# A change to a kernel

A Trainium2 kernel in raw Bass. Each change is traced through the code before it is run; then its result is given, and at the end why.

## The inputs

From the reference program:

~~~python
D_MODEL = 1024
BATCH = 1
SEQ = 256
DEPTH = 2
N_HEADS = 8
QK_NOPE_DIM = 128
QK_ROPE_DIM = 64
QK_DIM = QK_NOPE_DIM + QK_ROPE_DIM
V_HEAD_DIM = 128
Q_LORA_RANK = 384
KV_LORA_RANK = 256
ROPE_THETA = 10000.0
Q_BLOCK = 128
POOL_WINDOWS = (2, 4, 8, 16)
N_POOL_GROUPS = 4
POOL_GROUP_DIM = 128
POOL_DIM = N_POOL_GROUPS * POOL_GROUP_DIM
N_BRANCHES = 2
IN_DIM = POOL_DIM + Q_LORA_RANK + KV_LORA_RANK + QK_ROPE_DIM + N_BRANCHES * D_MODEL
SPLIT_POINTS = (POOL_DIM,
                POOL_DIM + Q_LORA_RANK,
                POOL_DIM + Q_LORA_RANK + KV_LORA_RANK,
                POOL_DIM + Q_LORA_RANK + KV_LORA_RANK + QK_ROPE_DIM)
D_FF = 2816
NORM_EPS = 1e-6
kernel_name = "macaron_gated_pool_mla_trunk"
_drawn_inputs = setup_inputs
def setup_inputs(seed: int = 0) -> dict:
    key = jax.random.key(seed)
    ks = jax.random.split(key, 24)
    f32 = jnp.float32
    def w(k, shape, fan_in):
        return jax.random.normal(k, shape, f32) * (fan_in ** -0.5)
    def gain(k, shape):
        return 1.0 + 0.02 * jax.random.normal(k, shape, f32)
    L, D = DEPTH, D_MODEL
    offsets = jax.random.randint(ks[1], (BATCH, 1), 0, 4096, dtype=jnp.int32)
    positions = offsets + jnp.arange(SEQ, dtype=jnp.int32)[None, :]
    return {
        "x": jax.random.normal(ks[0], (BATCH, SEQ, D), f32),
        "positions": positions,
        "norm_ffn1": gain(ks[2], (L, D)),
        "ffn1_up": w(ks[3], (L, D, 2 * D_FF), D),
        "ffn1_down": w(ks[4], (L, D_FF, D), D_FF),
        "norm_mix": gain(ks[5], (L, D)),
        "w_in": w(ks[6], (L, D, IN_DIM), D),
        "b_gate": 0.02 * jax.random.normal(ks[7], (L, N_BRANCHES * D), f32),
        "pool_maps": w(ks[8], (L, N_POOL_GROUPS, POOL_GROUP_DIM, POOL_GROUP_DIM), POOL_GROUP_DIM),
        "pool_scale": 1.0 + 0.1 * jax.random.normal(ks[9], (L, POOL_DIM), f32),
        "w_pool_proj": w(ks[10], (L, POOL_DIM, D), POOL_DIM),
        "q_latent_norm": gain(ks[11], (L, Q_LORA_RANK)),
        "w_uq": w(ks[12], (L, Q_LORA_RANK, N_HEADS * QK_DIM), Q_LORA_RANK),
        "kv_latent_norm": gain(ks[13], (L, KV_LORA_RANK)),
        "w_ukv": w(ks[14], (L, KV_LORA_RANK, N_HEADS * (QK_NOPE_DIM + V_HEAD_DIM)), KV_LORA_RANK),
        "w_attn_proj": w(ks[15], (L, N_HEADS * V_HEAD_DIM, D), N_HEADS * V_HEAD_DIM),
        "w_out": w(ks[16], (L, D, D), D),
        "norm_ffn2": gain(ks[17], (L, D)),
        "ffn2_up": w(ks[18], (L, D, 2 * D_FF), D),
        "ffn2_down": w(ks[19], (L, D_FF, D), D_FF),
        "final_norm": gain(ks[20], (D,)),
    }
def setup_inputs(seed=0):
    import zlib
    import numpy as np
    out = dict(_drawn_inputs(seed))
    spreads = {}
    factors = {'norm_ffn1': 4.667,
     'norm_mix': 4.07,
     'b_gate': 8.0,
     'q_latent_norm': 8.0,
     'kv_latent_norm': 8.0,
     'norm_ffn2': 5.67,
     'final_norm': 2.956}
    for name, (base, spread) in spreads.items():
        noise = np.random.default_rng([zlib.crc32(name.encode()), seed]).standard_normal(out[name].shape)
        drawn = base * np.exp(spread * noise) if base else spread * noise
        out[name] = __import__('jax').numpy.asarray(drawn.astype(out[name].dtype))
    for name, factor in factors.items():
        out[name] = (out[name] * factor).astype(out[name].dtype)
    return out
~~~

## The kernel

This version passes the check below. Parts that the changes do not touch are left out, as marked.

~~~python
import numpy as np
from contextlib import ExitStack
import concourse.bass as bass
from concourse import mybir
F32 = mybir.dt.float32
F32R = mybir.dt.float32r
I32 = mybir.dt.int32
ACT = mybir.ActivationFunctionType
ALU = mybir.AluOpType
AX = mybir.AxisListType
P = 128
S, D, DEPTH = 256, 1024, 2
TB = S // P
KD = D // P
HEADS, NOPE, ROPE, VD = 8, 128, 64, 128
QK = NOPE + ROPE
QR, KVR = 384, 256
WINDOWS = (2, 4, 8, 16)
PG = len(WINDOWS)
# ... lines 20 to 22 left out
EPS = 1e-6
THETA = 10000.0
SCALE = float(QK) ** -0.5
MASKED = -1e30
CH = 256
# ... lines 28 to 33 stand in the diff
C_POOL, C_Q, C_KV, C_GATE = 0, POOL, POOL + QR, POOL + QR + KVR + ROPE
KVW = KVR + ROPE
FFN_GROUPS = 3 * NCH
M_Q, M_KV, M_POOL, M_G0, M_G1, M_G2, M_MAPS, M_G3 = 0, 2, 4, 6, 8, 10, 12, 13
# ... lines 38 to 41 left out
MIX_GROUPS = M_WO + 4
MIX0 = FFN_GROUPS
FFN2_0 = FFN_GROUPS + MIX_GROUPS
GROUPS = 2 * FFN_GROUPS + MIX_GROUPS
# ... lines 46 to 55 left out
NORM_T_BANK = ((6, 7), (0, 2))
MERGE_T_BANK = ((6, 7), (3, 1))
def shape_constants():
    ident = np.eye(P, dtype=np.float32)
# ... lines 60 to 69 left out
    half = ROPE // 2
    freq = np.float32(THETA) ** (-np.arange(0, ROPE, 2, dtype=np.float32) / np.float32(ROPE))
    freq = freq.astype(np.float32)
    quarter = np.float32(np.pi / 2)
# ... lines 74 to 85 left out
class Event:
    def __init__(self, sem, per_layer, first=0):
        self.sem, self.per_layer, self.first = sem, per_layer, first
    def upto(self, layer, n):
        return layer * self.per_layer + (n + self.first)
def trunk(nc, x_in, positions, gains, ffn1_up, ffn1_down, w_in, b_gate, pool_maps, pool_scale,
          w_pool_proj, q_latent_norm, w_uq, kv_latent_norm, w_ukv, w_attn_proj, w_out,
          ffn2_up, ffn2_down, c_ident, c_causal, c_window, c_inv_count, c_rotary, out):
    with ExitStack() as ctx:
        def sb(name, shape, dt=F32):
            return ctx.enter_context(nc.sbuf_tensor(name, shape, dt))
        def sem(name):
            return ctx.enter_context(nc.semaphore(name))
        def event(name, per_layer, first=0):
            return Event(sem(name), per_layer, first)
        x = sb("x", [P, TB, D])
        xs = sb("xs", [P, TB, D])
        raw = sb("raw", [P, RING, GROUP])
        w_hi = sb("w_hi", [P, RING, GROUP], F32R)
        w_lo = sb("w_lo", [P, RING, GROUP], F32R)
        xT = sb("xT", [P, 2, KD, S], F32R)
        pair1 = sb("pair1", [P, 2, KD, S], F32R)
        small_T = sb("small_T", [P, 2, 4 * S], F32R)
# ... lines 109 to 114 left out
        ident = sb("ident", [P, P])
# ... lines 116 to 118 left out
        gain = sb("gain", [P, D])
# ... lines 120 to 123 left out
        stat = sb("stat", [P, 32])
        psum = ctx.enter_context(nc.psum_tensor("psum", [P, 8, N512], F32))
# ... lines 126 to 141 left out
        NSQ, NMS, NRS = 0, 2, 4
        LSQ, LMS, LRS = 6, 10, 14
        SMX, SNM, SSUM, SINV = 18, 22, 26, 28
        stat2 = sb("stat2", [P, 2, 16])
        half_neg, neg_one = sb("half_neg", [P, 2]), sb("neg_one", [P, 4])
# ... lines 147 to 154 left out
        causal_f = turns[:, 0:P]
        window_f = gates[:, 1, 2 * S:8 * S]
        square_junk = scores[:, :, :].rearrange("p a n -> p (a n)")[:, 0:D]
# ... lines 158 to 173 stand in the diff
        normed = [event(f"normed{h}", 3 * TB, TB) for h in range(2)]
        norm_tr = event("norm_tr", 3 * QUARTERS, QUARTERS)
        norm_hi = event("norm_hi", 3 * QUARTERS, QUARTERS)
        norm_lo = event("norm_lo", 3 * QUARTERS, QUARTERS)
        sq_done = event("sq_done", 3 * TB)
        ms_done = event("ms_done", 3 * TB)
        rstd_done = event("rstd_done", 3 * TB)
        gu_done = event("gu_done", 2 * NCH)
# ... lines 182 to 186 left out
        y_done = event("y_done", 3 + 2 + 3)
# ... lines 188 to 209 left out
        ups, downs = (ffn1_up, ffn2_up), (ffn1_down, ffn2_down)
        def blk(t):
            return slice(t * P, (t + 1) * P)
        def flat(v, i):
            return v[:, i].rearrange("p a n -> p (a n)")
        def products(eng, L, ev, i, t, g):
            if t == 0:
                eng.wait_ge(ev.sem, ev.upto(L, i + 1))
            else:
                eng.wait_ge(w_used.sem, w_used.upto(L, g + 1))
        def quarter(s, h, t):
            return QUARTERS * (s - 1) + TB * h + t + 1
        def normed_count(s, t):
            return TB * (s - 1) + t + 1
        def half(h):
            return slice(h * N512, (h + 1) * N512)
        def part_count(p, part):
            return PART_ORDER.index((p, part)) + 1
        def y_ready(eng, L, s, h, t):
            n = TB * h + t
            if s != 2:
                g = FFN_GROUPS if s == 1 else GROUPS
                if n == 3:
                    eng.wait_ge(w_used.sem, w_used.upto(L, g))
# ... lines 234 to 239 left out
        def tr_view(bank):
            return psum[:, bank, :].rearrange("p (k n) -> p k n", k=4)
# ... lines 242 to 273 left out
        def split_pieces(m):
# ... lines 275 to 284 left out
            def src(a, b):
# ... lines 286 to 293 left out
        def _(sp):
            def load(L, q, r, src, dst=None):
# ... lines 296 to 298 left out
                sp.wait_ge(w_lo_done.sem, w_lo_done.upto(L, RING * q + r + 1 - RING))
                sp.sem_inc(loads_begun, 1)
                sp.dma_start(dst, src).then_inc(raw_landed[r], 16)
            def load_up(L, f, q, r, j, a):
                src = ups[f][L, a * 4 * P:(a + 1) * 4 * P, :].rearrange("(k p) (u n) -> p k u n", p=P, u=2)
                dst = raw[:, r, :].rearrange("p (k u n) -> p k u n", k=4, u=2)
                load(L, q, r, src[:, :, 0, bass.ds(j * CH, CH)], dst[:, :, 0, :])
# ... lines 306 to 330 stand in the diff
                return pool.dma_start(dst, src.to_broadcast(list(dst.shape))).then_inc(landed, 16)
# ... lines 332 to 338 stand in the diff
                    pool.dma_start(pos_col_i[:, :], positions.rearrange("b (t p) -> p (b t)", p=P)).then_inc(pos_landed, 16)
                pool.dma_start(causal_f, c_causal).then_inc(const_landed, 16)
                pool.dma_start(window_f, c_window).then_inc(const_landed, 16)
# ... lines 342 to 344 left out
            def rsqrt(dst, src, width, done):
                return pool.tensor_tensor(dst, src, half_neg[:, 0:width], ALU.pow).then_inc(done.sem, 1)
            def norm_rsqrt(L, s):
                for t in range(TB):
                    pool.wait_ge(ms_done.sem, ms_done.upto(L, TB * s + t + 1))
                    rsqrt(stat[:, NRS + t:NRS + t + 1], stat[:, NMS + t:NMS + t + 1], 1, rstd_done)
# ... lines 351 to 362 left out
            def rotary_angles():
# ... lines 364 to 371 left out
                pool.wait_ge(ident_landed, 16)
# ... lines 373 to 386 left out
            def normalise(L, p):
                row, st = scores[:, p % 2, :], stat2[:, p % 2, :]
                pool.wait_ge(exp_done.sem, exp_done.upto(L, p + 1))
                pool.tensor_tensor(st[:, 12:16], st[:, 8:12], neg_one[:, :], ALU.pow).then_inc(inv_done.sem, 1)
# ... lines 391 to 395 left out
            def gained(h, t):
                pool.tensor_tensor(xs[:, t, half(h)], x[:, t, half(h)], gain[:, half(h)],
                                   ALU.mult).then_inc(normed[h].sem, 1)
            def second_half(L, s):
                pool.wait_ge(gain_landed, (L * 3 + s) * 16)
                for t in range(TB):
                    pool.wait_ge(x_ready.sem, x_ready.upto(L, quarter(s, 1, t)))
                    gained(1, t)
            def next_gain(L, s):
                for h in range(2):
                    pool.wait_ge(normed[h].sem, normed[h].upto(L, normed_count(s, TB - 1)))
                broadcast(gain[:, :], gains[bass.ds(L * 3 + s + 1, 1), :], gain_landed)
            pool.wait_ge(exponent_set, 2)
            def rest(L):
# ... lines 410 to 417 left out
                for i in range(2):
                    pool.wait_ge(lat_ms.sem, lat_ms.upto(L, i + 1))
                    rs = stat[:, LRS + 2 * i:LRS + 2 * i + 2]
                    rsqrt(rs, stat[:, LMS + 2 * i:LMS + 2 * i + 2], 2, lat_rstd)
                    pool.wait_ge(lat_rstd.sem, lat_rstd.upto(L, i + 1))
                    pool.tensor_tensor(rs, rs, stat[:, NRS:NRS + TB], ALU.mult).then_inc(lat_scale.sem, 1)
                for p in range(PAIRS):
                    normalise(L, p)
# ... lines 426 to 455 stand in the diff
                else:
                    r = m - MIX_GROUPS
                    split(L, FFN2_0 // RING, r, None, UPS[r] + 1)
            def high(L, after, n, dst, src, done):
                act.wait_ge(after.sem, after.upto(L, n))
                act.activation(dst, src, ACT.Copy).then_inc(done.sem, 1)
            def squares(L, s):
                for t in range(TB):
                    act.wait_ge(x_ready.sem, x_ready.upto(L, quarter(s, 1, t)))
                    if t:
# ... lines 466 to 475 stand in the diff
                if isinstance(j, int) and j == 0:
                    act.wait_ge(rstd_done.sem, rstd_done.upto(L, 2 * TB * f + TB))
                for t in range(TB):
                    products(act, L, gu_done, f * NCH + j, t, gu_group(f, j))
                    act.activation(silu_sb[:, t, :], psum[:, GU_BANK + t, 0:CH], ACT.Silu,
                                   scale=rstd(t)).then_inc(silu_done.sem, 1)
            def hidden(L, f, j):
                high(L, hid_tr, f * NCH + j + 1, small_T[:, 0, hid_cols(j)], psum[:, TR_BANK, :], hid_hi)
            def ffn(L, f):
                q0 = f * FFN2_0 // RING
# ... lines 486 to 488 left out
                with nc.scalar.Fori(1, NCH - 1) as j:
# ... lines 490 to 493 left out
                    split(L, q0 + j + 1, 0, None, u0 + j + 2)
                j = NCH - 1
                split(L, q0 + j, 1, None, (f + 1) * UPS[1])
                hidden(L, f, j - 1)
                split(L, q0 + j, 2, None, u2 + UPS[2])
# ... lines 499 to 504 stand in the diff
                    src = psum[:, 2 + part, :]
                    if part == QRO:
                        high(L, rope_done, p + 1, flat(pair(p, part), 0), src, part_hi)
                        continue
                    if part == VV and p >= 2:
                        act.wait_ge(pv_done.sem, pv_done.upto(L, p - 1))
                    part_products(act, L, p, part)
                    act.activation(flat(pair(p, part), 0), src, ACT.Copy).then_inc(part_hi.sem, 1)
            def softmax(L, p):
# ... lines 514 to 516 left out
                for i, (cols, bank) in enumerate(zip(ROWS, (6, 6, 7, 7))):
                    n = cols.stop - cols.start
                    src = psum[:, bank, (i % 2) * n:(i % 2 + 1) * n]
# ... lines 520 to 531 left out
            def latent_squares(L, i):
                done, m, bank, dst, n = ((q_done, M_Q, 4, qlat_s, QR), (kv_done, M_KV, 2, kvlat_s, KVR))[i]
                for t in range(TB):
                    products(act, L, done, 0, t, MIX0 + m + 1)
                    act.wait_ge(rstd_done.sem, rstd_done.upto(L, TB + t + 1))
                    c = LSQ + 2 * i + t
                    act.activation(dst[:, t, 0:n], psum[:, bank + t, 0:n], ACT.Square, scale=rstd(t),
                                   accum_out=stat[:, c:c + 1]).then_inc(lat_sq.sem, 1)
# ... lines 540 to 543 left out
            def mixer(L):
# ... lines 545 to 551 left out
                for t in range(TB):
                    products(act, L, xp_done, 0, t, MIX0 + M_POOL + 1)
                    act.activation(xpt[:, 0, t, :], psum[:, 6 + t, :], ACT.Copy, scale=rstd(t)).then_inc(xp_hi.sem, 1)
# ... lines 555 to 615 left out
                split_mix(L, 33)
                split_mix(L, 34)
                norm(L, 2, 0)
            def merge_norm(L, h):
# ... lines 620 to 637 stand in the diff
                norm(L, 1, 0)
                split_mix(L, 2)
                norm(L, 1, 1)
                squares(L, 1)
                mixer(L)
                split(L, FFN2_0 // RING, 2, None, UPS[2] + 1)
                norm(L, 2, 1)
# ... lines 645 to 651 stand in the diff
                return dve.scalar_tensor_tensor(out=dst, in0=a, scalar=c, in1=b, op0=ALU.mult, op1=ALU.add)
            def times(dst, a, b):
                return dve.tensor_tensor(dst, a, b, ALU.mult)
            def minus(dst, a, b):
                return dve.tensor_tensor(dst, a, b, ALU.subtract)
            def split(L, q, r, m=None):
                dve.wait_ge(w_hi_done.sem, w_hi_done.upto(L, RING * q + r + 1))
                for dst, src in split_pieces(m):
                    last = minus(dst(w_lo[:, r, :]), src(raw[:, r, :]), dst(w_hi[:, r, :].bitcast(F32)))
                last.then_inc(w_lo_done.sem, 1)
# ... lines 662 to 666 left out
            def low(L, high_done, n, dst, src, hi, done):
                dve.wait_ge(high_done.sem, high_done.upto(L, n))
                minus(dst, src, hi.bitcast(F32)).then_inc(done.sem, 1)
            def update(L, s, h, t):
                y_ready(dve, L, s, h, t)
                bank = 2 * t + h
                mul_add(x[:, t, half(h)], psum[:, bank, :], 1.0 if s == 2 else 0.5,
                        x[:, t, half(h)]).then_inc(x_ready.sem, 1)
                if h == 0:
                    dve.wait_ge(x_ready.sem, x_ready.upto(L, quarter(s, h, t)))
                    gained(t)
            def gained(t):
                times(xs[:, t, half(0)], x[:, t, half(0)], gain[:, half(0)]).then_inc(normed[0].sem, 1)
            def mean_squares(L, s):
                for t in range(TB):
                    dve.wait_ge(sq_done.sem, sq_done.upto(L, TB * s + t + 1))
                    dve.tensor_scalar(stat[:, NMS + t:NMS + t + 1], stat[:, NSQ + t:NSQ + t + 1], 1.0 / D, EPS,
                                      ALU.mult, ALU.add).then_inc(ms_done.sem, 1)
            def norm_low(L, s, h, t):
                low(L, norm_hi, quarter(s, h, t), xT[:, 1, 4 * h:4 * h + 4, blk(t)],
                    tr_view(NORM_T_BANK[h][t]), xT[:, 0, 4 * h:4 * h + 4, blk(t)], norm_lo)
            def rstd(t):
                return stat[:, NRS + t:NRS + t + 1]
            def into_mixer(L):
                dve.wait_ge(gain_landed, (L * 3 + 1) * 16)
# ... lines 692 to 695 left out
                norm_low(L, 1, 0, 1)
                update(L, 1, 1, 1)
                split_mix(L, 1)
                norm_low(L, 1, 1, 0)
# ... lines 700 to 705 stand in the diff
                update(L, 2, 0, 1)
                split_mix(L, 33)
                split_mix(L, 34)
                norm_low(L, 2, 0, 0)
# ... lines 710 to 716 left out
            def hidden_product(L, f, j):
                for t in range(TB):
                    n = (f * NCH + j) * TB + t + 1
                    dve.wait_ge(silu_done.sem, silu_done.upto(L, n))
                    dve.scalar_tensor_tensor(out=act_sb[:, t, :], in0=psum[:, GU_BANK + t, CH:2 * CH], scalar=rstd(t),
                                             in1=silu_sb[:, t, :], op0=ALU.mult, op1=ALU.mult).then_inc(act_done.sem, 1)
# ... lines 723 to 725 left out
            def ffn(L, f):
                q0 = f * FFN2_0 // RING
# ... lines 728 to 735 left out
                j = NCH - 1
                split(L, q0 + j, 1)
                hidden(L, f, j - 1)
                split(L, q0 + j, 2)
# ... lines 740 to 745 stand in the diff
                    g = gates[:, t, c * N512:(c + 1) * N512]
                    dve.wait_ge(bias_landed, (L + 1) * 16 * TB)
                    products(dve, L, gate_done, c, t, MIX0 + (M_G0, M_G1, M_G2, M_G3)[c] + 1)
                    mul_add(g, psum[:, t, :], rstd(t), g).then_inc(gate_biased.sem, 1)
            def latent_norm(L, i):
                bank, dst, n, g0 = ((4, qlat_s, QR, 0), (2, kvlat_s, KVR, QR))[i]
# ... lines 752 to 759 left out
            def latent_mean_squares(L, i):
                n = (QR, KVR)[i]
                dve.wait_ge(lat_sq.sem, lat_sq.upto(L, 2 * i + 2))
                dve.tensor_scalar(stat[:, LMS + 2 * i:LMS + 2 * i + 2], stat[:, LSQ + 2 * i:LSQ + 2 * i + 2],
                                  1.0 / n, EPS, ALU.mult, ALU.add).then_inc(lat_ms.sem, 1)
            def rotate_key(L):
# ... lines 766 to 776 left out
                for i in range(2):
                    dve.tensor_tensor(kvlat_s[:, :, KVR + i * ROPE:KVR + (i + 1) * ROPE], rot_a, rot_b,
                                      ALU.add).then_inc(krot_step.sem, 1)
# ... lines 780 to 784 left out
            def pool_scale_rows(L, i):
                products(dve, L, pool_done, 0, i, MIX0 + M_MAPS)
                src = banks(6)
# ... lines 788 to 792 left out
                else:
                    scale = pscale[:, bass.ds(L, 1), :].rearrange("p l g -> p (l g)")
# ... lines 795 to 801 left out
            def operands(L, p, which):
                for part in which:
                    src = psum[:, 2 + part, :]
# ... lines 805 to 838 left out
            def mixer(L):
# ... lines 840 to 915 left out
                merge_low(L, 0, 1)
                gate_b(L, 1)
                merge_low(L, 1, 0)
# ... lines 919 to 954 stand in the diff
                nc.tensor.matmul(dst, a_hi, b_hi, start=first, stop=False)
                nc.tensor.matmul(dst, a_hi, b_lo, start=False, stop=False)
                return nc.tensor.matmul(dst, a_lo, b_hi, start=False, stop=last)
            def wait(ev, L, n):
                pe.wait_ge(ev.sem, ev.upto(L, n))
            def weights(L, q, r):
                wait(w_lo_done, L, RING * q + r + 1)
                return w_hi[:, r, :], w_lo[:, r, :]
            def mix_weights(L, m):
                return weights(L, (MIX0 + m) // RING, m % RING)
            def tiles(dst, src, count, done=None):
                for k in range(count):
                    last = nc.tensor.transpose(dst[:, k * P:(k + 1) * P], src[:, k * P:(k + 1) * P], ident[:, :])
                if done is not None:
                    last.then_inc(done.sem, 1)
                return last
            def turn_norm(L, s, h, t):
                wait(normed[h], L, normed_count(s, t))
                tiles(psum[:, NORM_T_BANK[h][t], :], xs[:, t, half(h)], 4, norm_tr)
# ... lines 974 to 987 stand in the diff
                                      first=(a == 0 and k == 0), last=(a == halves - 1 and k == 3))
# ... lines 989 to 1004 stand in the diff
                    for k in range(KCH):
                        last = nc.tensor.transpose(psum[:, TR_BANK, k * S + t * P:k * S + (t + 1) * P],
                                                   act_sb[:, t, k * P:(k + 1) * P], ident[:, :])
                last.then_inc(hid_tr.sem, 1)
            def down(L, f, q, r, j, between=None):
                hi, lo = weights(L, q, r)
# ... lines 1011 to 1017 stand in the diff
                    for k in range(KCH):
                        cols = slice(k * D + n * N512, k * D + (n + 1) * N512)
                        tile = slice(at + k * S + t * P, at + k * S + (t + 1) * P)
                        last = passes(psum[:, 2 * t + n, :], small_T[:, 0, tile], small_T[:, 1, tile],
                                      hi[:, cols], lo[:, cols], first=(first and k == 0),
                                      last=(final and k == KCH - 1))
                    if final and i < 3:
                        last.then_inc(y_done.sem, 1)
                last.then_inc(w_used.sem, 1)
# ... lines 1027 to 1038 stand in the diff
                    w = weights(L, q0 + j - 1, 2)
                    project(w, N512, gu, 0, xT, 2,
                            before=lambda t: wait(act_done, L, (f * NCH + j - 1) * TB + t + 1))
                    turn_hidden(L, f, j - 1)
# ... lines 1043 to 1047 left out
                def turn_next(i):
                    if i == 3:
                        turn_norm(L, 2 * f + 1, 0, 0)
                chunk(1)
# ... lines 1052 to 1059 stand in the diff
            def pair_queries(L, p):
                hi, lo = mix_weights(L, M_PAIR + 2 * p)
                for part, tile0 in ((QN, 0), (QRO, 2)):
                    free(L, p, part)
# ... lines 1064 to 1070 left out
                last.then_inc(w_used.sem, 1)
            def pair_keys(L, p):
# ... lines 1073 to 1088 left out
                last.then_inc(w_used.sem, 1)
            def pair_scores(L, p):
                wait(part_lo, L, part_count(p, KN))
                if p:
                    wait(exp_done, L, p)
                else:
                    wait(pool_scaled, L, 2)
# ... lines 1096 to 1105 left out
            def turn_probs(L, p):
                wait(prob_done, L, p + 1)
                if p:
                    wait(o_lo, L, p)
# ... lines 1110 to 1116 left out
            def pair_values(L, p):
                wait(prob_lo, L, p + 1)
                wait(part_lo, L, part_count(p, VV))
                v = pair(p, VV)
                for i in range(2):
# ... lines 1122 to 1124 left out
                    late = slice(2 * S + i * P, 2 * S + (i + 1) * P)
# ... lines 1126 to 1128 left out
            def latent(L, i):
                bank, src = ((4, qlat_s), (2, kvlat_s))[i]
# ... lines 1131 to 1135 left out
            def window_sums(L):
                wait(xp_lo, L, TB)
                for g in range(PG):
                    dst = psum[:, 6 + g // 2, (g % 2) * S:(g % 2 + 1) * S]
                    c = slice(g * P, (g + 1) * P)
                    early, late = window[:, g * S:(g + 1) * S], window[:, PG * S + g * P:PG * S + (g + 1) * P]
# ... lines 1142 to 1160 left out
            def mixer(L):
# ... lines 1162 to 1170 left out
                wait(rotary_ready, L, 1)
# ... lines 1172 to 1175 left out
                wait(lat_lo, L, 2 * TB)
# ... lines 1177 to 1183 left out
                wait(gate_biased, L, 4 * TB)
# ... lines 1185 to 1192 left out
                wait(part_lo, L, part_count(3, QRO))
                wait(pool_lo, L, 2)
# ... lines 1195 to 1198 left out
                wait(part_lo, L, part_count(3, VV))
# ... lines 1200 to 1202 left out
                wait(a_gated, L, TB)
                wait(o_lo, L, 2)
# ... lines 1205 to 1207 left out
                wait(a_gated, L, 2 * TB)
                project(w, N512, (4, 5), 0, oT, 2)
                w = mix_weights(L, M_AP + 2)
                wait(o_lo, L, PAIRS)
                project(w, N512, (2, 3), 1, oT, 2, b_done)
                project(mix_weights(L, M_AP + 3), N512, (4, 5), 1, oT, 2, b_done,
                        before=lambda t: turn_merged(L, 0, 0) if t else None)
                turn_merged(L, 0, 1)
                def merged_first(t):
                    if t:
                        turn_merged(L, 1, 0)
                    wait(mrg_lo, L, t + 1)
# ... lines 1220 to 1223 left out
                project(w, N512, (0, 2), 1, xT, 2, y_done, before=lambda t: wait(mrg_lo, L, TB + t + 1))
                project(mix_weights(L, M_WO + 2), N512, (1, 3), 0, xT, 2)
                project(mix_weights(L, M_WO + 3), N512, (1, 3), 1, xT, 2, y_done,
# ... lines 1227 to 1236 stand in the diff
_CONSTANTS = ("c_ident", "c_causal", "c_window", "c_inv_count", "c_rotary")
_INS = ("ffn1_up", "ffn1_down", "w_in", "b_gate", "pool_maps", "pool_scale", "w_pool_proj", "q_latent_norm",
        "w_uq", "kv_latent_norm", "w_ukv", "w_attn_proj", "w_out", "ffn2_up", "ffn2_down")
# ... lines 1240 to 1254 left out
~~~

## The check

Each version is built for the chip and then run in the instruction-level simulator with its race detector on. The run must end, and the outputs must be finite and agree with the reference within bounds. A version can fail by a data race, a semaphore race, a deadlock, NaN or inf, wrong values, a read of memory that it has not written, or a refusal by the build. The simulator fills memory that was never written with NaN and refuses most reads of bytes that still belong to an earlier tile.

## Change 1, to the kernel above

~~~diff
--- before.py
+++ after.py
@@ -28,6 +28,7 @@
 NCH = FF // CH
 KCH = CH // P
 GROUP = 2048
+WARM = 12
 RING = 3
 N512 = 512
 PAIRS = HEADS // 2
@@ -158,16 +159,20 @@
         ROWS = (slice(0, S), slice(S, 2 * S), slice(2 * S, 2 * S + P), slice(2 * S + P, 3 * S))
         loads_begun = sem("loads_begun")
         raw_landed = [sem(f"raw_landed{i}") for i in range(RING)]
-        x_landed = [sem(f"x_landed{t}") for t in range(TB)]
-        ident_landed, gain0_landed = sem("ident_landed"), sem("gain0_landed")
+        first_landed = [[sem(f"first_landed{a}{k}") for k in range(4)] for a in range(2)]
+        x_landed = [[sem(f"x_landed{h}{t}") for t in range(TB)] for h in range(2)]
+        ident_landed, gain0_landed = sem("ident_landed"), [sem(f"gain0_landed{h}") for h in range(2)]
+        warm_set = sem("warm_set")
+        first_hi, first_lo = sem("first_hi"), sem("first_lo")
+        final_x, final_sq, final_part = sem("final_x"), sem("final_sq"), sem("final_part")
+        final_ms, final_rstd, final_gained = sem("final_ms"), sem("final_rstd"), sem("final_gained")
         const_landed, out_landed = sem("const_landed"), sem("out_landed")
         gain_landed, latg_landed, bias_landed = sem("gain_landed"), sem("latg_landed"), sem("bias_landed")
         w_hi_done = event("w_hi_done", GROUPS)
         w_lo_done = event("w_lo_done", GROUPS, RING)
-        w_lo_half = event("w_lo_half", 1)
         w_used = event("w_used", GROUPS, RING)
         exponent_set, pos_landed = sem("exponent_set"), sem("pos_landed")
-        out_rows = sem("out_rows")
+        out_rows = [sem(f"out_rows{h}") for h in range(2)]
         rot_step, rotary_ready = sem("rot_step"), event("rotary_ready", 1)
         QUARTERS = 2 * TB
         x_ready = event("x_ready", 3 * QUARTERS, QUARTERS)
@@ -306,25 +311,36 @@
                 sp.dma_start(dst[:, :, 1, :], src[:, :, 1, bass.ds(j * CH, CH)]).then_inc(raw_landed[r], 16)
             def load_down(L, f, q, r, j):
                 load(L, q, r, downs[f][L, bass.ds(j * CH, CH), :].rearrange("(k p) n -> p k n", p=P))
+            def load_first(a):
+                src = ups[0][0, a * 4 * P:(a + 1) * 4 * P, :].rearrange("(k p) (u n) -> p k u n", p=P, u=2)
+                dst = raw[:, a, :].rearrange("p (k u n) -> p k u n", k=4, u=2)
+                for k in range(4):
+                    sp.dma_start(dst[:, k], src[:, k, :, 0:CH]).then_inc(first_landed[a][k], 16)
             def ffn(L, f):
                 q0 = f * FFN2_0 // RING
-                load_up(L, f, q0, 0, 0, 0)
-                load_up(L, f, q0, 1, 0, 1)
+                if L == 0 and f == 0:
+                    load_first(0)
+                    load_first(1)
+                else:
+                    load_up(L, f, q0, 0, 0, 0)
+                    load_up(L, f, q0, 1, 0, 1)
                 with nc.sync.Fori(1, NCH) as j:
                     load_up(L, f, q0 + j - 1, 2, j, 0)
                     load_up(L, f, q0 + j, 0, j, 1)
                     load_down(L, f, q0 + j, 1, j - 1)
                 load_down(L, f, q0 + NCH - 1, 2, NCH - 1)
-            with nc.sync.Fori(0, DEPTH) as L:
+            sp.dma_start(ident[:, :], c_ident).then_inc(ident_landed, 16)
+            for L in range(DEPTH):
                 ffn(L, 0)
                 for m in range(MIX_GROUPS):
                     load(L, (MIX0 + m) // RING, m % RING, mix_source(m, L))
                 ffn(L, 1)
             out_v = out.rearrange("b (t p) d -> p (b t) d", p=P)
             for t in range(TB):
-                sp.wait_ge(out_rows, t + 1)
-                sp.dma_start(out_v[:, t], xs[:, t, :]).then_inc(out_landed, 16)
-            sp.wait_ge(out_landed, 16 * TB)
+                for h in range(2):
+                    sp.wait_ge(out_rows[h], t + 1)
+                    sp.dma_start(out_v[:, t, half(h)], xs[:, t, half(h)]).then_inc(out_landed, 16)
+            sp.wait_ge(out_landed, 16 * TB * 2)
         @block.gpsimd
         def _(pool):
             def broadcast(dst, src, landed):
@@ -332,7 +348,7 @@
             pool.memset(half_neg[:, :], -0.5).then_inc(exponent_set, 1)
             pool.memset(neg_one[:, :], -1.0).then_inc(exponent_set, 1)
             def load_tables():
-                pool.wait_ge(raw_landed[1], 32)
+                pool.wait_ge(first_landed[1][3], 16)
                 pool.dma_start(rotary, c_rotary).then_inc(pos_landed, 16)
                 pool.dma_start(pos_row_i, positions[0:1, :].to_broadcast([P, S])).then_inc(pos_landed, 16)
                 with nc.allow_non_contiguous_dma(reason="256 positions"):
@@ -426,30 +442,47 @@
                 second_half(L, 2)
                 next_gain(L, 2)
                 norm_rsqrt(L, 2)
-                second_half(L, 3)
-            pool.wait_ge(gain0_landed, 16)
+            def last_rows():
+                for t in range(TB):
+                    pool.wait_ge(final_ms, t + 1)
+                    pool.tensor_tensor(stat[:, NRS + t:NRS + t + 1], stat[:, NMS + t:NMS + t + 1], half_neg[:, 0:1],
+                                       ALU.pow).then_inc(final_rstd, 1)
+                    if t == 0:
+                        pool.wait_ge(final_x, 3)
+                        pool.tensor_tensor(xs[:, 1, half(0)], x[:, 1, half(0)], gain[:, half(0)],
+                                           ALU.mult).then_inc(final_gained, 1)
+            pool.wait_ge(gain0_landed[0], 16)
+            pool.wait_ge(x_landed[0][1], 16)
+            gained(0, 1)
+            pool.wait_ge(gain0_landed[1], 16)
             for t in range(TB):
-                pool.wait_ge(x_landed[t], 16)
-                gained(0, t)
+                pool.wait_ge(x_landed[1][t], 16)
+                gained(1, t)
             pool.sem_inc(x_ready.sem, QUARTERS)
-            for t in range(TB):
-                gained(1, t)
             load_tables()
             norm_rsqrt(0, 0)
             rotary_angles()
             assert step[0] == ROT_STEPS, step[0]
-            with nc.gpsimd.Fori(0, DEPTH) as L:
+            for L in range(DEPTH):
                 rest(L)
-                norm_rsqrt(L, 3)
+                if L < DEPTH - 1:
+                    second_half(L, 3)
+                    norm_rsqrt(L, 3)
+                else:
+                    last_rows()
         @block.scalar
         def _(act):
             def split(L, q, r, m=None, twos=0):
                 per_layer = GROUPS // RING + 2 * UPS[r]
-                act.wait_ge(raw_landed[r], (L * per_layer + q + 1 + twos) * 16)
+                act.wait_ge(raw_landed[r], (L * per_layer + q + 1 + twos - (2 if r < 2 else 0)) * 16)
                 act.wait_ge(w_used.sem, w_used.upto(L, RING * q + r + 1 - RING))
                 for dst, src in split_pieces(m):
                     last = act.activation(dst(w_hi[:, r, :]), src(raw[:, r, :]), ACT.Copy)
                 last.then_inc(w_hi_done.sem, 1)
+            def first_split(a, k):
+                act.wait_ge(first_landed[a][k], 16)
+                piece = slice(k * N512, (k + 1) * N512)
+                act.activation(w_hi[:, a, piece], raw[:, a, piece], ACT.Copy).then_inc(first_hi, 1)
             def split_mix(L, m):
                 if m < MIX_GROUPS:
                     split(L, (MIX0 + m) // RING, m % RING, m, UPS[m % RING])
@@ -466,10 +499,12 @@
                         act.wait_ge(sq_done.sem, sq_done.upto(L, TB * s + t))
                     act.activation(square_junk, x[:, t, :], ACT.Square,
                                    accum_out=stat[:, NSQ + t:NSQ + t + 1]).then_inc(sq_done.sem, 1)
+            def norm_one(L, s, h, t):
+                high(L, norm_tr, quarter(s, h, t), xT[:, 0, 4 * h:4 * h + 4, blk(t)],
+                     tr_view(NORM_T_BANK[h][t]), norm_hi)
             def norm(L, s, h):
                 for t in range(TB):
-                    high(L, norm_tr, quarter(s, h, t), xT[:, 0, 4 * h:4 * h + 4, blk(t)],
-                         tr_view(NORM_T_BANK[h][t]), norm_hi)
+                    norm_one(L, s, h, t)
             def rstd(t):
                 return stat[:, NRS + t:NRS + t + 1]
             def silu(L, f, j):
@@ -499,6 +534,8 @@
                 silu(L, f, j)
                 if f == 0:
                     split_mix(L, 0)
+                elif L < DEPTH - 1:
+                    split(L + 1, 0, 0, None, 1)
                 hidden(L, f, j)
             def operands(L, p, which):
                 for part in which:
@@ -620,18 +657,30 @@
                 for t in range(TB):
                     high(L, mrg_tr, TB * h + t + 1, xT[:, 0, 4 * h:4 * h + 4, blk(t)],
                          tr_view(MERGE_T_BANK[h][t]), mrg_hi)
-            act.dma_start(ident[:, :], c_ident).then_inc(ident_landed, 16)
-            act.dma_start(x[:, 0, :], x_in[0, blk(0), :]).then_inc(x_landed[0], 16)
-            act.dma_start(gain[:, :], gains[0:1, :].to_broadcast([P, D])).then_inc(gain0_landed, 16)
-            act.dma_start(x[:, 1, :], x_in[0, blk(1), :]).then_inc(x_landed[1], 16)
+            for h in range(2):
+                act.dma_start(x[:, 0, half(h)], x_in[0, blk(0), half(h)]).then_inc(x_landed[h][0], 16)
+                act.dma_start(gain[:, half(h)], gains[0:1, half(h)].to_broadcast([P, N512])).then_inc(gain0_landed[h], 16)
+                act.dma_start(x[:, 1, half(h)], x_in[0, blk(1), half(h)]).then_inc(x_landed[h][1], 16)
             act.wait_ge(exponent_set, 1)
             act.activation(table_junk[:, :], half_neg[:, 0:1], ACT.Silu)
-            with nc.scalar.Fori(0, DEPTH) as L:
-                split(L, 0, 0, None, 1)
-                norm(L, 0, 0)
-                split(L, 0, 1, None, 1)
+            for L in range(DEPTH):
+                if L == 0:
+                    first_split(0, 0)
+                    norm_one(L, 0, 0, 0)
+                    first_split(0, 1)
+                    norm_one(L, 0, 0, 1)
+                    first_split(0, 2)
+                    first_split(0, 3)
+                    norm_one(L, 0, 1, 0)
+                    first_split(1, 0)
+                    norm_one(L, 0, 1, 1)
+                    for k in range(1, 4):
+                        first_split(1, k)
+                else:
+                    split(L, 0, 1, None, 1)
+                    norm(L, 0, 0)
+                    norm(L, 0, 1)
                 squares(L, 0)
-                norm(L, 0, 1)
                 split(L, 0, 2, None, 1)
                 ffn(L, 0)
                 split_mix(L, 1)
@@ -645,7 +694,16 @@
                 squares(L, 2)
                 act.activation(table_junk[:, :], half_neg[:, 0:1], ACT.Silu)
                 ffn(L, 1)
-            squares(DEPTH, 0)
+            for t in range(TB):
+                for h in range(2):
+                    act.wait_ge(final_x, 2 * t + h + 1)
+                    if t or h:
+                        act.wait_ge(final_sq, 2 * t + h)
+                    act.activation(square_junk[:, half(h)], x[:, t, half(h)], ACT.Square,
+                                   accum_out=stat[:, NSQ + 2 * t + h:NSQ + 2 * t + h + 1]).then_inc(final_sq, 1)
+            act.wait_ge(final_rstd, TB)
+            act.wait_ge(final_gained, 1)
+            act.activation(xs[:, 1, half(0)], xs[:, 1, half(0)], ACT.Copy, scale=rstd(1)).then_inc(out_rows[0], 1)
         @block.vector
         def _(dve):
             def mul_add(dst, a, c, b):
@@ -700,6 +758,74 @@
                 norm_low(L, 1, 1, 1)
                 split_mix(L, 2)
                 mean_squares(L, 1)
+            def into_ffn1(L):
+                dve.wait_ge(gain_landed, L * 3 * 16)
+                update(L - 1, 3, 0, 0)
+                update(L - 1, 3, 0, 1)
+                norm_low(L, 0, 0, 0)
+                update(L - 1, 3, 1, 0)
+                norm_low(L, 0, 0, 1)
+                update(L - 1, 3, 1, 1)
+                split(L, 0, 1)
+                norm_low(L, 0, 1, 0)
+                norm_low(L, 0, 1, 1)
+                mean_squares(L, 0)
+                split(L, 0, 2)
+            def first_split(a, k):
+                dve.wait_ge(first_hi, 4 * a + k + 1)
+                piece = slice(k * N512, (k + 1) * N512)
+                last = minus(w_lo[:, a, piece], raw[:, a, piece], w_hi[:, a, piece].bitcast(F32))
+                if k < 3:
+                    last.then_inc(first_lo, 1)
+                else:
+                    last.then_inc(w_lo_done.sem, 1)
+            def begin():
+                dve.memset(small_T[:, 0, 0:5 * P], 0.0).then_inc(warm_set, 1)
+                dve.sem_inc(w_lo_done.sem, RING)
+                dve.wait_ge(gain0_landed[0], 16)
+                dve.wait_ge(x_landed[0][0], 16)
+                gained(0)
+                first_split(0, 0)
+                norm_low(0, 0, 0, 0)
+                first_split(0, 1)
+                norm_low(0, 0, 0, 1)
+                first_split(0, 2)
+                first_split(0, 3)
+                norm_low(0, 0, 1, 0)
+                first_split(1, 0)
+                norm_low(0, 0, 1, 1)
+                for k in range(1, 4):
+                    first_split(1, k)
+                mean_squares(0, 0)
+                split(0, 0, 2)
+            def last_rows():
+                dve.wait_ge(gain_landed, DEPTH * 3 * 16)
+                for t in range(TB):
+                    for h in range(2):
+                        n = 2 * t + h
+                        if n < 3:
+                            dve.wait_ge(y_done.sem, y_done.upto(DEPTH - 1, 5 + n + 1))
+                        else:
+                            dve.wait_ge(w_used.sem, w_used.upto(DEPTH - 1, GROUPS))
+                        mul_add(x[:, t, half(h)], psum[:, 2 * t + h, :], 0.5, x[:, t, half(h)]).then_inc(final_x, 1)
+                    if t == 0:
+                        final_mean(0)
+                for h in range(2):
+                    final_scale(0, h)
+                    if h == 0:
+                        final_mean(1)
+                final_scale(1, 1)
+            def final_mean(t):
+                part, ms = stat[:, LMS + t:LMS + t + 1], stat[:, NMS + t:NMS + t + 1]
+                dve.wait_ge(final_sq, 2 * t + 2)
+                dve.tensor_scalar(part, stat[:, NSQ + 2 * t:NSQ + 2 * t + 1], 1.0 / D, EPS,
+                                  ALU.mult, ALU.add).then_inc(final_part, 1)
+                dve.wait_ge(final_part, t + 1)
+                mul_add(ms, stat[:, NSQ + 2 * t + 1:NSQ + 2 * t + 2], 1.0 / D, part).then_inc(final_ms, 1)
+            def final_scale(t, h):
+                dve.wait_ge(final_rstd, t + 1)
+                dve.scalar_tensor_tensor(out=xs[:, t, half(h)], in0=x[:, t, half(h)], scalar=rstd(t),
+                                         in1=gain[:, half(h)], op0=ALU.mult, op1=ALU.mult).then_inc(out_rows[h], 1)
             def into_ffn2(L):
                 dve.wait_ge(gain_landed, (L * 3 + 2) * 16)
                 update(L, 2, 0, 0)
@@ -740,6 +866,8 @@
                 hidden_product(L, f, j)
                 if f == 0:
                     split_mix(L, 0)
+                elif L < DEPTH - 1:
+                    split(L + 1, 0, 0)
                 hidden(L, f, j)
             def gate(L, c):
                 for t in range(TB):
@@ -919,36 +1047,17 @@
                 split_mix(L, 31)
                 merge_low(L, 1, 1)
                 split_mix(L, 32)
-            dve.sem_inc(w_lo_done.sem, 1)
-            dve.wait_ge(x_landed[0], 16)
-            dve.sem_inc(w_lo_done.sem, RING - 1)
-            with nc.vector.Fori(0, DEPTH) as L:
-                dve.wait_ge(w_hi_done.sem, w_hi_done.upto(L, 1))
-                early, late = slice(0, GROUP // 2), slice(GROUP // 2, GROUP)
-                minus(w_lo[:, 0, early], raw[:, 0, early], w_hi[:, 0, early].bitcast(F32)).then_inc(w_lo_half.sem, 1)
-                norm_low(L, 0, 0, 0)
-                minus(w_lo[:, 0, late], raw[:, 0, late], w_hi[:, 0, late].bitcast(F32)).then_inc(w_lo_done.sem, 1)
-                norm_low(L, 0, 0, 1)
-                split(L, 0, 1)
-                mean_squares(L, 0)
-                norm_low(L, 0, 1, 0)
-                norm_low(L, 0, 1, 1)
-                split(L, 0, 2)
+            for L in range(DEPTH):
+                if L == 0:
+                    begin()
+                else:
+                    into_ffn1(L)
                 ffn(L, 0)
                 into_mixer(L)
                 mixer(L)
                 into_ffn2(L)
                 ffn(L, 1)
-                dve.wait_ge(gain_landed, (L * 3 + 3) * 16)
-                for h in range(2):
-                    for t in range(TB):
-                        update(L, 3, h, t)
-            mean_squares(DEPTH, 0)
-            dve.wait_ge(normed[1].sem, normed[1].upto(DEPTH, normed_count(0, TB - 1)))
-            dve.wait_ge(norm_tr.sem, norm_tr.upto(DEPTH, quarter(0, 0, TB - 1)))
-            for t in range(TB):
-                dve.wait_ge(rstd_done.sem, rstd_done.upto(DEPTH, t + 1))
-                dve.tensor_scalar(xs[:, t, :], xs[:, t, :], rstd(t), None, ALU.mult).then_inc(out_rows, 1)
+            last_rows()
         @block.tensor
         def _(pe):
             def passes(dst, a_hi, a_lo, b_hi, b_lo, first, last):
@@ -974,14 +1083,14 @@
             def turn_merged(L, h, t):
                 wait(merged, L, TB * h + t + 1)
                 tiles(psum[:, MERGE_T_BANK[h][t], :], xs[:, t, half(h)], 4, mrg_tr)
-            def project(w, width, bank, a, stat_T, halves, done=None, before=None, halfway=None):
+            def project(w, width, bank, a, stat_T, halves, done=None, before=None, piece=None):
                 hi, lo = w
                 for t in range(TB):
                     if before is not None:
                         before(t)
                     for k in range(4):
-                        if halfway is not None and t == 0 and k == 2:
-                            halfway()
+                        if piece is not None and t == 0:
+                            piece(k)
                         cols = slice(k * width, (k + 1) * width)
                         last = passes(psum[:, bank[t], 0:width], stat_T[:, 0, 4 * a + k, blk(t)],
                                       stat_T[:, 1, 4 * a + k, blk(t)], hi[:, cols], lo[:, cols],
@@ -989,16 +1098,16 @@
                     if t == 0 and done is not None:
                         last.then_inc(done.sem, 1)
                 last.then_inc(w_used.sem, 1)
-            def first_product(L, s, w0, w1, width, bank, done, halfway=None):
+            def first_product(L, s, w0, w1, width, bank, done, piece=(None, None)):
                 def first_half(t):
                     if t == 1:
                         turn_norm(L, s, 1, 0)
                     wait(norm_lo, L, quarter(s, 0, t))
                 w = w0()
-                project(w, width, bank, 0, xT, 2, before=first_half, halfway=halfway)
+                project(w, width, bank, 0, xT, 2, before=first_half, piece=piece[0])
                 turn_norm(L, s, 1, 1)
                 w = w1()
-                project(w, width, bank, 1, xT, 2, done, before=lambda t: wait(norm_lo, L, quarter(s, 1, t)))
+                project(w, width, bank, 1, xT, 2, done, before=lambda t: wait(norm_lo, L, quarter(s, 1, t)), piece=piece[1])
             def turn_hidden(L, f, j):
                 for t in range(TB):
                     wait(act_done, L, (f * NCH + j) * TB + t + 1)
@@ -1011,7 +1120,7 @@
                 at = hid_cols(j).start
                 wait(hid_lo, L, f * NCH + j + 1)
                 first, final = isinstance(j, int) and j == 0, isinstance(j, int) and j == NCH - 1
-                order = [(t, n) for n in range(2) for t in range(TB)] if final else [(t, n) for t in range(TB) for n in range(2)]
+                order = [(t, n) for n in range(2) for t in range(TB)] if final and not (f and L == DEPTH - 1) else [(t, n) for t in range(TB) for n in range(2)]
                 for i, (t, n) in enumerate(order):
                     if i and between is not None:
                         between(i)
@@ -1027,12 +1136,18 @@
             def ffn(L, f):
                 q0 = f * FFN2_0 // RING
                 gu = (GU_BANK, GU_BANK + 1)
-                if f == 0:
-                    def first_weights():
-                        wait(w_lo_half, L, 1)
-                        return w_hi[:, 0, :], w_lo[:, 0, :]
-                    first_product(L, 0, first_weights, lambda: weights(L, 0, 1), N512, gu, gu_done,
-                                  halfway=lambda: weights(L, 0, 0))
+                if f == 0 and L == 0:
+                    def first_piece(a):
+                        def ready(k):
+                            if k < 3:
+                                pe.wait_ge(first_lo, 3 * a + k + 1)
+                            else:
+                                wait(w_lo_done, 0, a + 1)
+                        return ready
+                    first_product(L, 0, lambda: (w_hi[:, 0, :], w_lo[:, 0, :]), lambda: (w_hi[:, 1, :], w_lo[:, 1, :]),
+                                  N512, gu, gu_done, piece=(first_piece(0), first_piece(1)))
+                elif f == 0:
+                    first_product(L, 0, lambda: weights(L, 0, 0), lambda: weights(L, 0, 1), N512, gu, gu_done)
                 else:
                     first_product(L, 2, lambda: weights(L, q0, 0), lambda: weights(L, q0, 1), N512, gu, gu_done)
                 def chunk(j, between=None):
@@ -1052,8 +1167,11 @@
                 with nc.tensor.Fori(2, NCH - 1) as j:
                     chunk(j)
                 chunk(NCH - 1, turn_last)
-                down(L, f, q0 + NCH - 1, 2, NCH - 1, turn_next)
-                turn_norm(L, 2 * f + 1, 0, 1)
+                if f and L == DEPTH - 1:
+                    down(L, f, q0 + NCH - 1, 2, NCH - 1)
+                else:
+                    down(L, f, q0 + NCH - 1, 2, NCH - 1, turn_next)
+                    turn_norm(L, 2 * f + 1, 0, 1)
             def free(L, p, part):
                 if p:
                     wait(part_lo, L, part_count(p - 1, part))
@@ -1227,10 +1345,13 @@
                         before=lambda t: turn_norm(L, 2, 0, 0) if t else None)
                 turn_norm(L, 2, 0, 1)
             pe.sem_inc(w_used.sem, RING)
+            pe.wait_ge(warm_set, 1)
+            for _ in range(WARM):
+                nc.tensor.matmul(psum[:, 3, :], small_T[:, 0, 0:P], small_T[:, 0, P:5 * P], start=True, stop=True)
             pe.wait_ge(ident_landed, 16)
             for t in range(TB):
                 turn_norm(0, 0, 0, t)
-            with nc.tensor.Fori(0, DEPTH) as L:
+            for L in range(DEPTH):
                 ffn(L, 0)
                 mixer(L)
                 ffn(L, 1)
~~~

### Trace

1. Hunks in order.
 - Constants: `WARM = 12`.
 - Semaphores: adds `first_landed[a][k]`, `x_landed[h][t]`, `gain0_landed[h]`, `warm_set`, `first_hi`, `first_lo`, the `final_*` set and `out_rows[h]`; drops `w_lo_half`.
 - SP: `load_first` fills raw slots 0 and 1 in four pieces each; ident loads here; Python loops over L; output stored by halves.
 - Pool: `load_tables` waits `first_landed[1][3]`; `last_rows`; startup computes `gained(0, 1)`, `gained(1, 0)`, `gained(1, 1)`.
 - ACT: `split` subtracts 2 for r < 2; `first_split`; `norm_one`; next layer's split at the end of ffn; new startup; final squares.
 - DVE: `into_ffn1`, `first_split`, `begin`, `last_rows`, next layer's split.
 - PE: `piece` callbacks, `first_piece`, last-layer `down` order, 12 warm matmuls into bank 3.

2. Could a load into raw slots 0 to 2 run early? `load` waits w_lo_done at L·GROUPS + 3q+r+1 (the event's first=3 cancels -RING). The first ordinary load is q=0, r=2, value 3, supplied by `dve.sem_inc(w_lo_done.sem, RING)`. The load for q=1, r=0 needs 4, given by `first_split(0, 3)`, whose wait is `first_hi` 4. The next, q=1, r=1, needs 5, given by `first_split(1, 3)`. ACT's reads are ordered through first_hi. Closed.

3. Are the raw_landed counts right? The old first `load_up` added 32 to raw_landed[0] and to raw_landed[1]. Those DMAs now post to first_landed, so both sequences are 2 units of 16 lower for the whole run. The `- (2 if r < 2 else 0)` term matches, in layer 1 also. Closed.

4. Does the PE see the right pieces? For a=0 it waits first_lo 1, 2, 3 and then w_lo_done 4. For a=1 it waits first_lo 4, 5, 6 and then w_lo_done 5. DVE supplies three first_lo increments per a and one w_lo_done. The k-th piece is raw columns 512k to 512k+511, matching `cols` with width 512. Closed.

5. Warm matmuls: `small_T[:, 0, 0:5 * P]` is 640 of 1024 columns, written by the memset under warm_set. The stationary operand is 128 columns and the moving one 512, so the output is one full bank. Bank 3 is not among the startup transpose banks 6, 7, 0, 2. ACT's first small_T write waits `hid_tr`, which the PE posts later in its own order. Legality of the F32R memset: the output is SBUF and the value is zero; the Trainium skill does not say that it is refused.

6. Startup of the norm: who posts normed[0]? DVE's `begin` waits `gain0_landed[0]` and `x_landed[0][0]`, then `gained(0)` writes xs[:, 0, half(0)] with `.then_inc(normed[0].sem, 1)`. Pool waits `gain0_landed[0]` and `x_landed[0][1]`, then `gained(0, 1)` writes xs[:, 1, half(0)] and also increments `normed[0].sem`.

7. What does the PE wait for? `turn_norm(0, 0, 0, 0)` waits `normed[0]` at upto(0, normed_count(0, 0)). normed_count(0, 0) = 2·(-1)+0+1 = -1, and first = TB = 2, so the value is 1. It then transposes xs[:, 0, half(0)]. For t=1 the value is 2.

8. Can Pool's increment meet the wait for 1? A wait in Pool on the post of DVE's `gained(0)` would order the two. Pool's waits before `gained(0, 1)` are exponent_set (its own), gain0_landed[0] and x_landed[0][1]; none comes from DVE. Nor does DVE wait on Pool. The two x halves come from separate DMAs, and the Trainium skill's DMA page says completion is not FIFO per issuing engine. DVE also has a 640-column memset ahead of its multiply. Value 1 may therefore mean "t=1 is ready" while the PE reads t=0. Previously Pool did both rows in order, so 1 always meant t=0. This is a wait that two unordered increments can meet, at the PE's first wait on `normed[0]`. The possible stale read of xs[:, 0] is its consequence.

9. The same question for x_ready: Pool's `sem_inc(x_ready.sem, QUARTERS)` follows `pool.wait_ge(x_landed[1][t], 16)` for t=0, 1 and `x_landed[0][1]`. ACT's `squares(0, 0)` reads all of x[:, 0, :], but Pool never waits x_landed[0][0]. ACT runs `norm_one(0, 0, 0, 0)` earlier, which waits norm_tr 1 from the PE. With normed[0] waits of 1 and 2 both passed by the second transpose, both increments have arrived before `norm_one` for t=1, so DVE's wait on x_landed[0][0] covers it. Closed.

10. w_hi_done: ACT's `first_split` posts only first_hi. Two increments (groups 0 and 1) are gone, while DVE's `split(0, 0, 2)` still waits w_hi_done at 3. ACT's `split(0, 0, 2)` makes it 1. Does anything restore two? `w_hi_done` keeps first=0, and no changed line restores the two, so DVE needs two later ACT splits each time. In the first ffn's last chunk (f=0), DVE `split(L, q0 + j, 2)` needs value 33 for NCH=11. ACT stands at 31 after its own split of that group and 32 after `split_mix(L, 0)`. The next increment is `split_mix(L, 1)`, after `hidden(L, f, j)`, which waits hid_tr. That needs act_done from DVE's last `hidden_product`, printed after DVE's blocked split. This is a cycle, reached at the end of the first ffn.

11. Layer 1: ACT's `split(L + 1, 0, 0, None, 1)` and DVE's `split(L + 1, 0, 0)` pair with `into_ffn1`'s (0, 1) and (0, 2). No count is restored there either.

12. Final rows: out_rows[0] is posted by DVE (t=0) and ACT (t=1). ACT waits final_rstd 2, which follows final_ms 2 from `final_mean(1)`, issued after `final_scale(0, 0)`. That pair is ordered, unlike the startup pair. The final squares use stat columns 0 to 3 and the means reuse NMS columns 2 and 3: `final_mean(0)` writes column 2 from columns 0 and 1, while ACT writes column NSQ+2 = 2 for t=1, h=0. ACT's square waits only final_x 3. This is a further clash late in the run: DVE issues final_x 3 after `final_mean(0)`, but Pool's read of column 2 and ACT's write are unordered, since ACT does not wait final_rstd.

13. Ranking: the normed[0] wait is met at the start of the run, before any product. The ambiguity exists on every schedule because no edge orders the DVE and Pool increments, so a race detector should stop there. The w_hi_done shortfall is a certain hang but comes after almost a whole ffn. The stat overlap is last. The forecast is a semaphore race on normed[0], with a hang as the main alternative should the detector let the start through.

Verdict before the run: it fails with a semaphore race (chance of passing: 3 in 100).

### Result

The version was refused by the build.

~~~text
AssertionError: memset: ap has dtype dt.float32r, which MEMSET cannot write (the compiler back end fails NEFF generation with NCC_IXCG864, an ISA check); memset a float32 bitcast of the access pattern instead, ap.bitcast(dt.float32), which fills it with the constant's float32 bits (a float32r matmul truncates the low 12 mantissa bits of whatever the tile holds)
  line 1373, in kernel: trunk(nc, *args, out)
  line 707, in trunk: @block.vector
  line 1052, in _: begin()
  line 783, in begin: dve.memset(small_T[:, 0, 0:5 * P], 0.0).then_inc(warm_set, 1)
~~~

## Trying a fix

The message refuses the `memset` in `begin()`: `small_T` is declared `F32R`, a dtype MEMSET cannot write. The change added that line for the warm matmuls; step 5 let it through. The repair must fill the same 640 columns through a float32 view, keeping the `F32R` tile for the PE. The other printed memsets write `F32` tiles.

Build refusal hides faults the trace counts correctly, so they are mended too: step 8's unordered `normed[0]` posts, step 10's two missing `w_hi_done` posts, and step 12's column 2, which holds `NMS` and the square for t=1, h=0. `load_first` also omits two `loads_begun` posts that `load` made; any left-out wait on them likely needs the old count.

~~~diff
--- before.py
+++ after.py
@@ -315,4 +315,5 @@
                 src = ups[0][0, a * 4 * P:(a + 1) * 4 * P, :].rearrange("(k p) (u n) -> p k u n", p=P, u=2)
                 dst = raw[:, a, :].rearrange("p (k u n) -> p k u n", k=4, u=2)
+                sp.sem_inc(loads_begun, 1)
                 for k in range(4):
                     sp.dma_start(dst[:, k], src[:, k, :, 0:CH]).then_inc(first_landed[a][k], 16)
@@ -446,5 +447,5 @@
                 for t in range(TB):
                     pool.wait_ge(final_ms, t + 1)
-                    pool.tensor_tensor(stat[:, NRS + t:NRS + t + 1], stat[:, NMS + t:NMS + t + 1], half_neg[:, 0:1],
+                    pool.tensor_tensor(stat[:, NRS + t:NRS + t + 1], stat[:, LMS + TB + t:LMS + TB + t + 1], half_neg[:, 0:1],
                                        ALU.pow).then_inc(final_rstd, 1)
                     if t == 0:
@@ -454,4 +455,5 @@
             pool.wait_ge(gain0_landed[0], 16)
             pool.wait_ge(x_landed[0][1], 16)
+            pool.wait_ge(normed[0].sem, normed[0].upto(0, normed_count(0, 0)))
             gained(0, 1)
             pool.wait_ge(gain0_landed[1], 16)
@@ -666,4 +668,5 @@
             for L in range(DEPTH):
                 if L == 0:
+                    act.sem_inc(w_hi_done.sem, 2)
                     first_split(0, 0)
                     norm_one(L, 0, 0, 0)
@@ -781,5 +784,5 @@
                     last.then_inc(w_lo_done.sem, 1)
             def begin():
-                dve.memset(small_T[:, 0, 0:5 * P], 0.0).then_inc(warm_set, 1)
+                dve.memset(small_T[:, 0, 0:5 * P].bitcast(F32), 0.0).then_inc(warm_set, 1)
                 dve.sem_inc(w_lo_done.sem, RING)
                 dve.wait_ge(gain0_landed[0], 16)
@@ -817,5 +820,5 @@
                 final_scale(1, 1)
             def final_mean(t):
-                part, ms = stat[:, LMS + t:LMS + t + 1], stat[:, NMS + t:NMS + t + 1]
+                part, ms = stat[:, LMS + t:LMS + t + 1], stat[:, LMS + TB + t:LMS + TB + t + 1]
                 dve.wait_ge(final_sq, 2 * t + 2)
                 dve.tensor_scalar(part, stat[:, NSQ + 2 * t:NSQ + 2 * t + 1], 1.0 / D, EPS,
~~~

The float32 view makes the fill legal. Pool now posts `normed[0]` only after DVE's row, so 1 means t=0. ACT adds the two missing `w_hi_done` counts before its first ordinary split; no printed wait asks for 1 or 2. The final means move to columns 12 and 13, whose latent users are long finished. Pool's new wait depends on no Pool post. The PE block was not yet built, so a fault there is the main risk. Chance of passing: 77 in 100.

The patched version passed the check.

The patched version passed the whole check in the simulator; it was not run on a chip. The bitcast cures the refusal, and the warm matmuls stay. All the hunks ran together, so no run tested one alone, and the `loads_begun` hunk rests on a guess at left-out lines. Pool's row t=1 gives up its overlap with DVE's row t=0; a PE wait for both `normed[0]` posts, in place of its wait for 1 before the first transpose, should also do, though no run tested it.

## Why change 1 failed

The rule comes from the builder's message: MEMSET may not have a float32r output, and slicing a tile keeps its declared dtype. The assertion falls while the kernel is being traced, so neither the simulator nor its race detector runs. Before the change no printed memset wrote `small_T`; ACT filled its first half with activations in `hidden`. Zero has all bits clear, so the float32 view gives the matmuls exact zeros.

On a chip. The build refuses this version, so no program exists and nothing reaches a chip.

The trace in hindsight. Step 5 visited the deciding line and passed it wrongly. It named the `F32R` dtype, asked whether a rule refused the memset, and took finding none as leave to write that dtype. The `F32R` declaration and the operand without `.bitcast(F32)` were both printed. DVE's subtractions bitcast their `w_hi` input, but that shows only how it is read, so the refusal had to be known as a rule of the builder.

The ranking in step 13 fell with it: it began at the PE's first wait on `normed[0]`, although the build comes before any wait.

The faults counted in steps 8, 10 and 12 hold on recount, though no run tested them. Step 12 is wrong that ACT's square waits only `final_x` 3: it also waits `final_sq` 2, but ACT posts that itself, so it does not order Pool's read. The patched version changes each of the three places. The trace never counted `loads_begun`, whose two lost posts the patched version restores.

To carry over. When a change adds a memset, check the dtype of the access pattern it writes before any ordering: the builder refuses a float32r one before any race can show, and it takes a float32 bitcast of the same bytes.
